# A change to a kernel

A Trainium2 kernel in raw Bass. Each change is traced through the code before it is run; then its result is given, and at the end why.

## The inputs

From the reference program:

~~~python
D_MODEL = 1024
BATCH = 1
SEQ = 512
DEPTH = 2
DEC_BATCH = 1
DEC_SEQ = 64
PAST_LEN = 256
CHUNK = 64
Q_BLOCK = 128
N_HEADS = 8
Q_LORA = 256
KV_LORA = 128
NOPE_DIM = 64
ROPE_DIM = 32
V_DIM = 64
QK_DIM = NOPE_DIM + ROPE_DIM
ATTN_W = N_HEADS * V_DIM
POOL_W = D_MODEL - ATTN_W
POOL_WINDOWS = (2, 4, 8, 16)
POOL_GROUPS = len(POOL_WINDOWS)
POOL_GC = POOL_W // POOL_GROUPS
POOL_HIST = max(POOL_WINDOWS) - 1
IN_W = Q_LORA + KV_LORA + ROPE_DIM + POOL_W
MIX_W = ATTN_W + POOL_W
D_FF = 128 * ((8 * D_MODEL // 3 + 127) // 128)
N_EXPERTS = 8
TOP_K = 2
D_EXPERT = D_FF // 2
N_DENSE = (DEPTH + 1) // 2
N_MOE = DEPTH // 2
ROPE_THETA = 10000.0
EPS = 1e-6
ATTN_SCALE = QK_DIM ** -0.5
NEG_INF = -1e30
kernel_name = 'hymba_mla_pool_stream_step'
~~~

The reference program's inputs, by name, type and shape:

~~~text
x_prompt: float32 [1, 512, 1024]
x_sample: float32 [1, 64, 1024]
c_prompt: float32 [1, 1024]
c_sample: float32 [1, 1024]
cache_ckv: float32 [2, 1, 256, 128]
cache_krope: float32 [2, 1, 256, 32]
state_pool: float32 [2, 1, 15, 512]
g_mix: float32 [2, 1024]
g_ffn: float32 [2, 1024]
w_ada: float32 [2, 1024, 6144]
b_ada: float32 [2, 6144]
w_in: float32 [2, 1024, 928]
g_q_lat: float32 [2, 256]
g_kv_lat: float32 [2, 128]
w_uq: float32 [2, 256, 768]
w_ukv: float32 [2, 128, 1024]
g_qn_nope: float32 [2, 64]
g_qn_rope: float32 [2, 32]
g_kn_nope: float32 [2, 64]
g_kn_rope: float32 [2, 32]
w_pool: float32 [2, 4, 128, 128]
pool_scale: float32 [2, 512]
w_out: float32 [2, 1024, 1024]
w_ffn_gate: float32 [1, 1024, 2816]
w_ffn_up: float32 [1, 1024, 2816]
w_ffn_down: float32 [1, 2816, 1024]
w_router: float32 [1, 1024, 8]
b_router: float32 [1, 8]
w_exp_gate: float32 [1, 8, 1024, 1408]
w_exp_up: float32 [1, 8, 1024, 1408]
w_exp_down: float32 [1, 8, 1408, 1024]
~~~

## The kernel

This version passes the check below. Parts that the changes do not touch are left out, as marked.

~~~python
from contextlib import ExitStack
import concourse.bass as bass
from concourse import mybir
ALU = mybir.AluOpType
ACT = mybir.ActivationFunctionType
F32 = mybir.dt.float32
U32 = mybir.dt.uint32
F32R = mybir.dt.float32r
AX = mybir.AxisListType
P = 128
D = 1024
KD = D // P
T_P, T_S = 512, 64
T = T_P + T_S
HALF = T // 2
DEPTH = 2
PAST = 256
CHUNK = 64
NH = 8
Q_LORA, KV_LORA = 256, 128
NOPE, ROPE, VD = 64, 32, 64
QK = NOPE + ROPE
LAT = Q_LORA + KV_LORA + ROPE
POOL_G = 4
HIST = 15
N_EXP = 8
F_EXP = 1408
KF = F_EXP // P
W_GU = F_EXP // 4
W_DN = D // 4
GRP_T = 3
# ... lines 32 to 41 left out
N_DENSE_PARTS = 2
EPS = 1e-6
SCALE = QK ** -0.5
NEG = -1e30
TILES = [(t * P, min(P, T - t * P)) for t in range((T + P - 1) // P)]
KEYS = T_P + PAST + T_S
KTILES = [(t * P, min(P, KEYS - t * P)) for t in range((KEYS + P - 1) // P)]
NT, NKT = len(TILES), len(KTILES)
EXT = HIST + T_P + HIST + T_S
S_AT = HIST + T_P
SLOTS = 5
SLOT = 2 * KF * P
ADA_W = 256
ADA_PARTS = KD // 2
ADA_JOBS = 6 * DEPTH
EXP_N = KF + KD // 2
UNITS = [(i, h) for i in range(NT) for h in range(NH)]
# ... lines 59 to 77 stand in the diff
        def sb(name, shape, dt=F32):
            return ctx.enter_context(nc.sbuf_tensor(name, shape, dt))
        def sem(name):
            return ctx.enter_context(nc.semaphore(name))
        PS = ctx.enter_context(nc.psum_tensor("PS", [P, 8, 512], F32))
        big = sb("big", [P, SLOTS * SLOT + KD * T])
        ring = big[:, 0:SLOTS * SLOT].rearrange("p (s n) -> p s n", s=SLOTS)
        x = sb("x", [P, KD, T])
        hT = big[:, SLOTS * SLOT:].rearrange("p (k t) -> p k t", k=KD)
        dT = hT[:, 4:8, :]
# ... lines 88 to 93 left out
        ident = sb("ident", [P, P])
        ones = sb("ones", [P, P])
        eps = sb("eps", [P, 1])
        cs = sb("cs", [P, 2, NT, ROPE])
        ptab = sb("ptab", [P, POOL_G, 16])
        gmix = sb("gmix", [P, DEPTH, 2, KD])
        glat = sb("glat", [P, DEPTH, 3])
        g96 = sb("g96", [QK, DEPTH, 2])
        grow = sb("grow", [P, DEPTH, 2, ROPE])
        pscale = sb("pscale", [P, DEPTH, POOL_G])
        wr = sb("wr", [P, KD, N_EXP])
# ... lines 105 to 109 left out
        iota8 = sb("iota8", [P, N_EXP])
# ... lines 111 to 123 left out
        before = sb("before", [P, P])
# ... lines 125 to 128 left out
        zeros = sb("zeros", [P, D // 8])
        mixer_only = ctx.enter_context(ExitStack())
        def msb(name, shape, dt=F32):
            return mixer_only.enter_context(nc.sbuf_tensor(name, shape, dt))
        work = msb("work", [P, NH * (T + KEYS) + NKT * 512])
# ... lines 134 to 139 stand in the diff
        win = msb("win", [P, 2, EXT])
        rstd = msb("rstd", [P, T])
        tok = msb("tok", [P, 2, NH * QK])
        sq = msb("sq", [P, 2, NH * QK])
        ropeA = msb("ropeA", [P, NH, ROPE])
        ropeB = msb("ropeB", [P, NH, ROPE])
        ropeX = msb("ropeX", [P, NH, ROPE])
        kr = msb("kr", [P, NKT, ROPE])
# ... lines 148 to 156 left out
        bada = msb("bada", [P, DEPTH, 48])
        wpool = msb("wpool", [P, POOL_G * P])
# ... lines 159 to 178 left out
        rows4 = rest[:, 0:4 * D].rearrange("p (t n) -> p t n", t=4)
        hg = rest[:, GRP_T * F_EXP:GRP_T * (F_EXP + D)].rearrange("p (t n) -> p t n", t=GRP_T)
        const_in, x_in = sem("const_in"), sem("x_in")
        past_in = sem("past_in")
        out_sem = sem("stored")
        slot_full = [sem(f"slot_full{i}") for i in range(SLOTS)]
        setup = sem("setup")
# ... lines 186 to 191 stand in the diff
        rinv_done, rb_done = sem("rinv_done"), sem("rb_done")
        h_prompt, h_sample = sem("h_prompt"), sem("h_sample")
        z_done, z_stat, zn_done, lat_T, lat_done = sem("z_done"), sem("z_stat"), sem("zn_done"), sem("lat_T"), sem("lat_done")
        kr_done = sem("kr_done")
        u_done, u_copied, win_done, d_done, pool_done, pool_copied = (
            sem("u_done"), sem("u_copied"), sem("win_done"), sem("d_done"), sem("pool_done"), sem("pool_copied"))
        qk_done, qk_sq, qk_sum, qk_rms, qk_norm, krc_done, qk_T, qk_copied = (
            sem("qk_done"), sem("qk_sq"), sem("qk_sum"), sem("qk_rms"), sem("qk_norm"), sem("krc_done"), sem("qk_T"), sem("qk_copied"))
        v_copied = sem("v_copied")
        s_done, max_done, exp_done, pT_done, pT_copied, pv_done, o_scaled, o_T, o_copied = (
            sem("s_done"), sem("max_done"), sem("exp_done"), sem("pT_done"), sem("pT_copied"), sem("pv_done"), sem("o_scaled"),
            sem("o_T"), sem("o_copied"))
        mask_in = sem("mask_in")
        y_done, x_done = sem("y_done"), sem("x_done")
        silu_done, mid_done, acc_done = (
            sem("silu_done"), sem("mid_done"), sem("acc_done"))
        h_split_hi, h_split_lo, dw_split_hi, dw_split_lo, mid_split_hi, mid_split_lo, dense_unit = (
            sem("h_split_hi"), sem("h_split_lo"), sem("dw_split_hi"), sem("dw_split_lo"), sem("mid_split_hi"), sem("mid_split_lo"),
            sem("dense_unit"))
# ... lines 211 to 225 left out
        y_dst = nc.dram_tensor("y_slots", ((N_LIST - 1) * GRP, D), F32, kind="Internal").ap()
# ... lines 227 to 235 left out
        def dense_half(u):
            if u < 2 * KF:
                return u // 2, u % 2 * D, D
            m, j = (u - 2 * KF) // 2, u % 2
            return KF + m // 2, (m % 2) * KF * P + j * 6 * P, (KF - 6 if j else 6) * P
        def half(m, j):
            if m < 8:
# ... lines 243 to 251 stand in the diff
                self.eng, self.s, self.n = eng, s, 0
            def step(self, ins):
                ins.then_inc(self.s, 1)
# ... lines 255 to 258 left out
        def _(sp):
            def ffn_release(e, c):
                return dw_split_lo, e * DENSE_UNITS + (2 * c + 2 if c < KF else 2 * KF + 4 * (c - KF) + 4)
            def released(kind, n):
                if kind == "ada":
                    return ada_done, n + 1
# ... lines 265 to 271 stand in the diff
                    return ffn_release(n // EXP_N, n % EXP_N)
                return y_done, KD * n + 2 * int(kind[1]) + 2
            def fill(kind, n, src, width):
                if PREVIOUS[kind, n] is not None:
                    sp.wait_ge(*released(*PREVIOUS[kind, n]))
                s_ = SLOT_OF[kind, n]
                sp.dma_start(ring[:, s_, 0:width], src).then_inc(slot_full[s_], 16)
# ... lines 279 to 286 stand in the diff
            def store_caches(l):
                sp.wait_ge(lat_done, NT * (l + 1))
                sp.dma_start(o["ckv"][l, :, 0:T_P], ckvT[:, 0:T_P]).then_inc(out_sem, 16)
                sp.dma_start(o["ckv"][l, :, T_P:T], ckvT[:, T_P + PAST:KEYS]).then_inc(out_sem, 16)
                sp.wait_ge(kr_done, NT * (l + 1))
                sp.dma_start(o["krope"][l, :, 0:4, :], kr[:, 0:4, :]).then_inc(out_sem, 16)
                sp.dma_start(o["krope"][l, 0:T_S, 4, :], kr[0:T_S, NKT - 1, :]).then_inc(out_sem, 16)
                sp.wait_ge(u_copied, POOL_G * 3 * (l + 1))
                sp.dma_start(o["pool"][l, :, :, 0, :], uE[:, :, S_AT - HIST:S_AT]).then_inc(out_sem, 16)
                sp.dma_start(o["pool"][l, :, :, 1, :], uE[:, :, EXT - HIST:EXT]).then_inc(out_sem, 16)
            sp.dma_start(cT[:], d["c"]).then_inc(c_in, 16)
# ... lines 298 to 306 stand in the diff
                sp.dma_start(g96[0:NOPE, l, :], d["g_nope"][l]).then_inc(const_in, 16)
                for j in range(2):
                    sp.dma_start(grow[:, l, j, :], d["g_rope"][l, j].partition_broadcast(P)).then_inc(const_in, 16)
            sp.dma_start(br[:], d["b_router"].partition_broadcast(P)).then_inc(const_in, 16)
            sp.dma_start(wpool[:], d["w_pool"][0]).then_inc(const_in, 16)
            for j in range(2):
                sp.dma_start(kr[:, 4 + j, :], d["krope"][0, j]).then_inc(past_in, 16)
# ... lines 314 to 327 stand in the diff
            for e in range(N_DENSE_PARTS):
                for c in range(EXP_N):
                    fill("dense", e * EXP_N + c, d["w_gu"][e, c] if c < KF else d["w_dn"][e, c - KF], 2 * D if c < KF else SLOT)
            fill_projections(1)
            sp.wait_ge(acc_done, KD * N_DENSE_PARTS + 1)
            sp.wait_ge(qk_copied, 2 * QKT)
            sp.wait_ge(out_sem, 16 * 6)
            for b in range(2):
                sp.dma_start(kr[:, 4 + b, :], d["krope"][1, b]).then_inc(past_in, 16)
            sp.dma_start(ckvT[:, T_P:T_P + PAST], d["ckv"][1]).then_inc(past_in, 16)
            sp.dma_start(work[QK:QKM, 0:NH * (T + KEYS)], d["chunk_mask"]).then_inc(mask_in, 16)
            sp.dma_start(wpool[:], d["w_pool"][1]).then_inc(wpool_in, 16)
            sp.wait_ge(d_done, 4)
            sp.dma_start(uE[:, :, S_AT:S_AT + HIST], d["hist"][1]).then_inc(past_in, 16)
# ... lines 342 to 379 left out
        def _(pe):
            def have(kind, n):
                pe.wait_ge(slot_full[SLOT_OF[kind, n]], 16 * FILL_OF[kind, n])
                return SLOT_OF[kind, n]
# ... lines 384 to 414 left out
            def ada_here(l, stage, i):
                if l == 0:
                    for kind, n in ADA_AT.get((stage, i), ()):
                        if kind == "chunk":
                            ada_chunk(n)
                        else:
                            ada_turn(n)
            def mixer(l):
                def latents(t):
                    at, n = TILES[t]
                    if at + n > T_P:
                        pe.wait_ge(h_sample, KD * (2 * l + 1))
                    if t >= 2:
# ... lines 428 to 436 stand in the diff
                    mm.then_inc(z_done, 1)
                def latents_turn(t):
# ... lines 439 to 442 left out
                    for b in range(3):
                        mm = pe.transpose(PS[:, 2 + t % 2, b * P:b * P + n], tok[0:n, t % 2, b * P:(b + 1) * P], ident[0:n, 0:n])
                    mm.then_inc(lat_T, 1)
                for t in range(NT):
# ... lines 447 to 466 stand in the diff
                pe.wait_ge(lat_done, NT * (l + 1))
                pe.wait_ge(kr_done, NT * (l + 1))
# ... lines 469 to 476 stand in the diff
                            pe.wait_ge(v_copied, NKT * l + j - NT - 1)
                    if j < NT:
                        at, n = TILES[j]
                        for h in range(2):
                            for k in range(2):
                                mm = pe.matmul(PS[0:n, b0 + h, 0:384], qlT[:, k, at:at + n], wq[:, k, h * 384:(h + 1) * 384],
                                               start=(k == 0), stop=(k == 1))
                    else:
                        at, n = KTILES[j - NT]
                        for h in range(2):
                            mm = pe.matmul(PS[0:n, b0 + h, :], ckvT[:, at:at + n], wk[:, h * 512:(h + 1) * 512], start=True, stop=True)
                    mm.then_inc(qk_done, 1)
                def heads_turn(j):
                    at, n = TILES[j] if j < NT else KTILES[j - NT]
                    pe.wait_ge(qk_norm, QKT * l + j + 1)
                    if j >= NT:
# ... lines 493 to 527 stand in the diff
                def scores(u):
                    i, h = UNITS[u]
                    at, n = TILES[i]
                    k0, nk = (0, at + P) if i < 4 else (T_P, PAST + T_S)
                    if u >= S_BUF:
                        pe.wait_ge(exp_done, U * l + u - S_BUF + 1)
# ... lines 534 to 536 left out
                def probs_turn(u):
                    i, h = UNITS[u]
                    n = TILES[i][1]
                    pe.wait_ge(exp_done, U * l + u + 1)
                    if u >= P_BUF:
                        pe.wait_ge(pT_copied, U * l + u - P_BUF + 1)
# ... lines 543 to 545 left out
                def values(u):
# ... lines 547 to 549 left out
                    if h == 0 and i >= 2:
                        pe.wait_ge(o_copied, NT * l + i - 1)
# ... lines 552 to 562 left out
                for u in range(U + 3):
                    if u < U:
                        scores(u)
                    if 2 <= u < U + 2:
                        probs_turn(u - 2)
                    if u >= 3:
                        values(u - 3)
# ... lines 570 to 585 stand in the diff
                    for u in range(DENSE_UNITS):
                        pe.wait_ge(dw_split_lo, e * DENSE_UNITS + u + 1)
# ... lines 588 to 731 left out
        def _(act):
# ... lines 733 to 750 left out
            def norm(n):
                l, which = n // 2, n % 2
                if which == 1:
                    squares(n)
                act.wait_ge(ms_done, n + 1)
                act.activation(rms[:, 0, :], PS[0:NORM_T, 6, 0:NORM_N], ACT.Sqrt, bias=eps[0:NORM_T, :], scale=1.0 / D).then_inc(rms_done, 1)
                act.wait_ge(mod_done, 6 * l + 3 * which + 2)
                act.wait_ge(amod_done, n + 1)
                for k in range(KD):
                    act.wait_ge(hn_done, KD * n + k + 1)
                    act.activation(hT[:, k, 0:T_P], hT[:, k, 0:T_P], ACT.Identity, bias=mod[:, l, 24 * which + k, 0:1],
                                   scale=amod[:, l, which, k, 0:1]).then_inc(h_prompt, 1)
            def ada_rows(job):
                act.wait_ge(ada_done, ADA_PARTS * (job + 1))
                if job:
                    act.wait_ge(modT_done, job)
                act.copy(modrow[:], PS[:, 7, 0:ADA_W]).then_inc(row_done, 1)
            def ada_here(l, stage, i):
                if l == 0:
                    for kind, n in ADA_AT.get((stage, i), ()):
                        if kind == "chunk" and n % ADA_PARTS == ADA_PARTS - 1:
                            ada_rows(n // ADA_PARTS)
            def mixer(l):
                for t, (at, n) in enumerate(TILES):
                    act.wait_ge(z_done, NT * l + t + 1)
                    if t >= 2 or l > 0:
                        act.wait_ge(kr_done, NT * l + t - 1)
                    b = t % 2
                    for j, (c0, w) in enumerate(((0, Q_LORA), (Q_LORA, KV_LORA), (Q_LORA + KV_LORA, ROPE))):
                        chain.step(act.activation(sq[0:n, b, c0:c0 + w], PS[0:n, b, c0:c0 + w], ACT.Square,
                                                  scale=float(w) ** -0.5, accum_out=stat[0:n, b, j:j + 1]))
                    chain.sync()
# ... lines 783 to 800 stand in the diff
                    act.wait_ge(qk_done, QKT * l + j + 1)
                    if j >= 2:
                        act.wait_ge(qk_sum, QKT * l + j - 1)
                    if j < NT:
                        act.activation(sq[0:n, j % 2, :].rearrange("p (h n) -> p h n", h=2), PS[0:n, b0:b0 + 2, 0:384],
                                       ACT.Square).then_inc(qk_sq, 1)
                    else:
                        act.activation(sq[0:n, j % 2, 0:512], PS[0:n, b0, :], ACT.Square).then_inc(qk_sq, 1)
                        act.copy(V[0:n, j - NT, :], PS[0:n, b0 + 1, :]).then_inc(v_copied, 1)
                    act.wait_ge(qk_sum, QKT * l + j + 1)
                    chain.step(act.activation(rst[0:n, j % 2, 0:8], stat[0:n, j % 2, 0:8], ACT.Sqrt, bias=eps[0:n, :], scale=1.0 / NOPE))
                    act.activation(rst[0:n, j % 2, 8:16], stat[0:n, j % 2, 8:16], ACT.Sqrt, bias=eps[0:n, :],
# ... lines 813 to 824 stand in the diff
                    at, n = TILES[i]
                    act.wait_ge(o_T, NT * l + i + 1)
                    act.copy(hT[:, 0:4, at:at + n], PS[:, O_BANK[i % 2], :].rearrange("p (b t) -> p b t", b=4)[:, :, 0:n]).then_inc(o_copied, 1)
                for u in range(U):
                    i, h = UNITS[u]
                    at, n = TILES[i]
                    nk = at + P if i < 4 else PAST + T_S
                    act.wait_ge(max_done, U * l + u + 1)
                    if u >= S_BUF:
                        act.wait_ge(pT_done, U * l + u - S_BUF + 1)
                    if h == 0 and i >= 2:
                        act.wait_ge(o_scaled, NT * l + i - 1)
                    act.activation(prob[0:n, u % S_BUF, 0:nk], PS[0:n, u % S_BUF, 0:nk], ACT.Exp, bias=nmax[0:n, u % S_BUF:u % S_BUF + 1],
                                   accum_out=psumr[0:n, i % 2, h:h + 1]).then_inc(exp_done, 1)
# ... lines 839 to 844 stand in the diff
                kat = at if t < 4 else T_P + PAST
                act.wait_ge(lat_T, NT * l + t + 1)
                for b in range(2):
                    chain.step(act.activation(qlT[:, b, at:at + n], PS[:, 2 + t % 2, b * P:b * P + n], ACT.Copy, scale=glat[:, l, b:b + 1]))
                if l == 1 and t == 0:
                    act.wait_ge(out_sem, 16 * 6)
                act.activation(ckvT[:, kat:kat + n], PS[:, 2 + t % 2, 2 * P:2 * P + n], ACT.Copy, scale=glat[:, l, 2:3]).then_inc(lat_done, 1)
            def heads_out(l, j):
                at, n = TILES[j] if j < NT else KTILES[j - NT]
# ... lines 854 to 860 stand in the diff
                act.wait_ge(h_prompt, KD * (2 * l + 2))
                for k in range(KD):
                    act.wait_ge(h_sample, KD * (2 * l + 1) + k + 1)
                    act.copy(h_hi[:, k, :], hT[:, k, :]).then_inc(h_split_hi, 1)
                act.wait_ge(out_sem, 16 * 6)
                with act.Fori(0, N_DENSE_PARTS) as e:
                    def split(u):
                        c, a, w = dense_half(u)
                        s_ = SLOT_OF["dense", c]
                        act.wait_ge(slot_full[s_], (e * (EXP_N // SLOTS) + FILL_OF["dense", c]) * 16)
                        act.wait_ge(dense_unit, e * DENSE_UNITS + u + 1)
                        act.copy(dw_hi[:, u % 2, 0:w], ring[:, s_, a:a + w]).then_inc(dw_split_hi, 1)
                    split(0)
                    for u in range(DENSE_UNITS):
                        if u + 1 < DENSE_UNITS:
                            split(u + 1)
                        if u < 2 * KF and u % 2 == 1:
                            c, b0 = u // 2, 4 * (u // 2 % 2)
# ... lines 879 to 937 left out
            def experts():
                for u in range(3):
                    split_unit(0, u)
                for t, (at, n) in enumerate(TILES):
# ... lines 942 to 944 left out
                    b0 = 2 + 2 * (t % 2)
                    act.copy(rows4[0:n, t % 2, :].rearrange("p (b n) -> p b n", b=2), PS[0:n, b0:b0 + 2, :]).then_inc(rows_copied, 1)
# ... lines 947 to 956 left out
            act.activation(scT[:, :, 0:2], cT[:], ACT.Silu).then_inc(silu_c, 1)
            act.wait_ge(setup, 1)
# ... lines 959 to 968 stand in the diff
        @block.vector
        def _(dve):
# ... lines 971 to 983 left out
            def norm(n):
                dve.wait_ge(rms_done, n + 1)
                dve.reciprocal(rms[:, 1, :], rms[:, 0, :]).then_inc(rinv_done, 1)
                dve.wait_ge(rb_done, n + 1)
                for k in range(KD):
                    dve.tensor_tensor(hT[:, k, :].rearrange("p (h t) -> p h t", h=2), x[:, k, :].rearrange("p (h t) -> p h t", h=2),
                                      PS[:, 6:8, 0:HALF], ALU.mult).then_inc(hn_done, 1)
# ... lines 991 to 1002 left out
            def ada_here(l, stage, i):
                if l == 0:
                    for kind, n in ADA_AT.get((stage, i), ()):
                        if kind == "turn":
                            modulation(n)
# ... lines 1008 to 1013 left out
            def rotate(dst, src, tab, t, n, heads):
# ... lines 1015 to 1018 left out
                chain.step(dve.tensor_tensor(A, src, cos, ALU.mult))
                chain.step(dve.tensor_tensor(B[:, :, 0:hr], src[:, :, hr:ROPE], sin[:, :, 0:hr], ALU.mult))
                chain.step(dve.tensor_tensor(B[:, :, hr:ROPE], src[:, :, 0:hr], sin[:, :, hr:ROPE], ALU.mult))
# ... lines 1022 to 1028 stand in the diff
                    chain.step(dve.reciprocal(rst[0:n, b, 0:3], rst[0:n, b, 0:3]))
                    chain.sync()
                    if t >= 2:
                        dve.wait_ge(lat_T, NT * l + t - 1)
                    chain.step(dve.tensor_scalar(tok[0:n, b, 0:Q_LORA], PS[0:n, b, 0:Q_LORA], rst[0:n, b, 0:1], None, ALU.mult))
                    dve.tensor_scalar(tok[0:n, b, Q_LORA:Q_LORA + KV_LORA], PS[0:n, b, Q_LORA:Q_LORA + KV_LORA], rst[0:n, b, 1:2],
                                      None, ALU.mult).then_inc(zn_done, 1)
# ... lines 1036 to 1048 stand in the diff
                    dve.wait_ge(win_done, POOL_G * l + b + 1)
                    s = win[:, b % 2, :]
                    chain.step(dve.scalar_tensor_tensor(out=dT[:, b, 0:T_P], in0=s[:, HIST:S_AT], scalar=1.0 / w, in1=uE[:, b, HIST:S_AT],
                                                        op0=ALU.mult, op1=ALU.subtract))
                    dve.scalar_tensor_tensor(out=dT[:, b, T_P:T], in0=s[:, S_AT + HIST:EXT], scalar=1.0 / w, in1=uE[:, b, S_AT + HIST:EXT],
                                             op0=ALU.mult, op1=ALU.subtract).then_inc(d_done, 1)
                for j in range(QKT):
                    n = TILES[j][1] if j < NT else KTILES[j - NT][1]
                    b, b0 = j % 2, Q_BANK[j % 2]
                    dve.wait_ge(qk_sq, QKT * l + j + 1)
                    if j >= 2:
                        dve.wait_ge(qk_T, 2 * (QKT * l + j - 1))
                    if j < NT:
                        heads = sq[0:n, b, :].rearrange("p (h c) -> p h c", h=NH)
                        chain.step(dve.tensor_reduce(stat[0:n, b, 0:8], heads[:, :, 0:NOPE], AX.X, ALU.add))
                        dve.tensor_reduce(stat[0:n, b, 8:16], heads[:, :, NOPE:QK], AX.X, ALU.add).then_inc(qk_sum, 1)
# ... lines 1065 to 1072 left out
                    if j < NT:
                        for g in range(2):
                            src = PS[0:n, b0 + g, 0:384].rearrange("p (h c) -> p h c", h=4)
# ... lines 1076 to 1086 left out
                U = len(UNITS)
# ... lines 1088 to 1094 left out
                def copy_probs(u):
# ... lines 1096 to 1100 left out
                    src, dst = PS[:, S_BUF + u % P_BUF, :], probT[:, u % P_BUF, :]
                    if i < 4:
                        w = (i + 1) * P
                        dve.tensor_copy(dst[:, 0:w], src[:, 0:w]).then_inc(pT_copied, 1)
                    else:
                        v = lambda b, n_, lo, hi: b[0:n_, lo * P:hi * P].rearrange("p (b t) -> p b t", t=P)[:, :, 0:n]
                        chain.step(dve.tensor_copy(v(dst, P, 0, 2), v(src, P, 0, 2)))
                        dve.tensor_copy(v(dst, T_S, 2, 3), v(src, T_S, 2, 3)).then_inc(pT_copied, 1)
                def outputs_scale(i):
                    n = TILES[i][1]
                    dve.wait_ge(exp_done, U * l + NH * (i + 1))
                    chain.step(dve.reciprocal(rinv[0:n, :], psumr[0:n, i % 2, :]))
                    chain.sync()
                    dve.wait_ge(pv_done, U * l + NH * (i + 1))
                    if i >= 1:
                        dve.wait_ge(o_T, NT * l + i)
                    dve.tensor_tensor(otok[0:n, :].rearrange("p (h v) -> p h v", h=NH), PS[0:n, O_BANK[i % 2], :].rearrange("p (h v) -> p h v", h=NH),
                                      rinv[0:n, :].unsqueeze(2).to_broadcast([n, NH, VD]), ALU.mult).then_inc(o_scaled, 1)
                for u in range(U + 3):
                    if u < U:
                        largest(u)
                    if 2 <= u < U + 2:
# ... lines 1123 to 1128 stand in the diff
                    dve.wait_ge(y_done, KD * l + m + 1)
                    add_gated(2 * (m % 3), l, m, 16, x_done)
                    if m:
# ... lines 1132 to 1276 left out
            def ffn(l):
# ... lines 1278 to 1280 left out
                with dve.Fori(0, N_DENSE_PARTS) as e:
# ... lines 1282 to 1284 left out
                        dve.tensor_tensor(dw_lo[:, u % 2, 0:w], ring[:, SLOT_OF["dense", c], a:a + w], dw_hi[:, u % 2, 0:w].bitcast(F32),
                                          ALU.subtract).then_inc(dw_split_lo, 1)
                    split(0)
                    for u in range(DENSE_UNITS + 1):
                        turned = 2 <= u <= 2 * KF and u % 2 == 0
                        if turned:
                            c, b0 = u // 2 - 1, 4 * ((u // 2 - 1) % 2)
                            dve.wait_ge(silu_done, e * KF + c + 1)
                            dve.wait_ge(dense_unit, e * DENSE_UNITS + 2 * c + 4)
                            dve.tensor_tensor(mid[:, c % 2, :].rearrange("p (h t) -> p h t", h=2), sg[:, c % 2, :].rearrange("p (h t) -> p h t", h=2),
                                              PS[:, b0 + 2:b0 + 4, 0:HALF], ALU.mult).then_inc(mid_done, 1)
# ... lines 1296 to 1307 left out
                dve.memset(uE[:, :, 0:HIST], 0.0).then_inc(setup, 1)
            dve.memset(scT[:], 0.0).then_inc(c_cleared, 1)
            dve.memset(ones[:], 1.0).then_inc(acc_done, 1)
# ... lines 1311 to 1326 stand in the diff
        @block.gpsimd
        def _(pool):
            chain = Chain(pool, pool_chain)
            def tables(l):
                if l:
                    pool.wait_ge(qk_norm, QKT)
                hr = ROPE // 2
                for j, tab in enumerate((qtab, ktab)):
                    for half, lo, hi in ((0, 0, ROPE), (1, 0, hr), (1, hr, ROPE)):
                        ga, gb = (lo, hi) if half == 0 else (hr - lo, hr - lo + hr)
                        pool.tensor_tensor(tab[:, half, :, lo:hi], cs[:, half, :, lo:hi],
                                           grow[:, l, j, ga:gb].unsqueeze(1).to_broadcast([P, NT, hi - lo]), ALU.mult).then_inc(tab_done, 1)
            def norm(n):
                l, which = n // 2, n % 2
                pool.wait_ge(mod_done, 6 * l + 3 * which + 2)
                pool.wait_ge(amod_done, n + 1)
                for k in range(KD):
                    pool.wait_ge(hn_done, KD * n + k + 1)
                    pool.tensor_scalar(hT[:, k, T_P:T], hT[:, k, T_P:T], amod[:, l, which, k, 1:2], mod[:, l, 24 * which + k, 1:2],
                                       ALU.mult, ALU.add).then_inc(h_sample, 1)
            def windows(l):
                pool.wait_ge(setup, l + 1)
                pool.wait_ge(past_in, 64 * (l + 1))
                for b in range(POOL_G):
                    pool.wait_ge(u_copied, 3 * (POOL_G * l + b + 1))
                    if b >= 1 or l:
                        pool.wait_ge(d_done, POOL_G * l + b)
                    src = uE[:, b, :]
                    for i in range(b + 1):
                        dst = win[:, (b + b - i) % 2, :]
# ... lines 1357 to 1360 left out
                        src = dst
                    pool.tensor_tensor(src[:, HIST:HIST + 16], src[:, HIST:HIST + 16], ptab[:, b, :], ALU.mult).then_inc(win_done, 1)
            def rope_keys(l):
                for j in range(NKT):
                    n = KTILES[j][1]
                    jj = j + NT
                    pool.wait_ge(qk_T, 2 * (QKT * l + jj - 1))
                    rows = tok[0:n, jj % 2, :].rearrange("p (h c) -> p h c", h=NH)
                    pool.tensor_copy(rows[:, :, NOPE:QK], kr[0:n, j:j + 1, :].to_broadcast([n, NH, ROPE])).then_inc(krc_done, 1)
            pool.memset(zeros[:], 0.0).then_inc(zero_set, 1)
# ... lines 1371 to 1382 stand in the diff
            pool.wait_ge(pos_done, 1)
            for k in range(2):
                for t, (at, n) in enumerate(TILES):
# ... lines 1386 to 1400 left out
            with pool.Fori(0, pool.value_load(tab[0:1, 13:14], min_val=N_EXP, max_val=N_EXP + MAX_OVER)) as i:
                pool.wait_ge(g_T, (i + 1) * GRP_T)
                n = gather(i + 1)
                dst = y_dst.rearrange("(g t p) n -> g p t n", t=GRP_T, p=P)[bass.ds(i, 1)].rearrange("a p t n -> (a p) t n")
# ... lines 1405 to 1419 left out
def constants():
# ... lines 1421 to 1425 left out
    cs = np.stack([np.concatenate([c, c], 1), np.concatenate([-s, s], 1)]).astype(np.float32)
    cs = cs.reshape(2, NT, P, ROPE).transpose(2, 0, 1, 3)
    ptab = np.ones((P, POOL_G, 16), np.float32)
# ... lines 1429 to 1431 left out
    iota8 = np.tile(np.arange(N_EXP, dtype=np.float32), (P, 1))
    p = np.arange(P)
    before = (p[:, None] < p[None, :]).astype(np.float32)
# ... lines 1435 to 1444 left out
def kernel(**inp):
# ... lines 1446 to 1453 left out
    w_lat = w_in[..., :LAT].transpose(0, 2, 1, 3)
# ... lines 1455 to 1511 left out
~~~

## The check

Each version is built for the chip and then run in the instruction-level simulator with its race detector on. The run must end, and the outputs must be finite and agree with the reference within bounds. A version can fail by a data race, a semaphore race, a deadlock, NaN or inf, wrong values, a read of memory that it has not written, or a refusal by the build. The simulator fills memory that was never written with NaN and refuses most reads of bytes that still belong to an earlier tile.

## Change 1, to the kernel above

~~~diff
--- before.py
+++ after.py
@@ -59,19 +59,24 @@
 MASKS = T_P // P
 QKM = QK + MASKS
 S_BUF, P_BUF = 3, 2
-CHUNKS = [("ada", n, n % SLOTS) for n in range(2 * ADA_PARTS)]
-CHUNKS += [("t0", 0, 3), ("t1", 0, 4), ("u0", 0, 0), ("u1", 0, 1), ("q", 0, 2)]
-CHUNKS += [("ada", n, (3, 4, 0, 1)[n % 4]) for n in range(2 * ADA_PARTS, ADA_JOBS * ADA_PARTS)]
-CHUNKS += [("o0", 0, 2), ("o1", 0, 3), ("o2", 0, 4), ("o3", 0, 0)]
-CHUNKS += [("dense", e * EXP_N + c, (c + 1) % SLOTS) for e in range(N_DENSE_PARTS) for c in range(EXP_N)]
-CHUNKS += [("t0", 1, 1), ("t1", 1, 2), ("u0", 1, 3), ("u1", 1, 4), ("q", 1, 0), ("o0", 1, 1), ("o1", 1, 2), ("o2", 1, 3), ("o3", 1, 4)]
+def ada_slot(n):
+    return n % SLOTS if n < 2 * ADA_PARTS else 1 + n % (2 if n < 20 else 3 if n < 30 else 4)
+CHUNKS = [("ada", n, ada_slot(n)) for n in range(2 * ADA_PARTS)]
+CHUNKS += [("u0", 0, 3), ("u1", 0, 4), ("q", 0, 0)]
+CHUNKS += [("ada", n, ada_slot(n)) for n in range(2 * ADA_PARTS, ADA_JOBS * ADA_PARTS)]
+CHUNKS += [("o0", 0, 0), ("o1", 0, 1), ("o2", 0, 2), ("o3", 0, 3)]
+CHUNKS += [("dense", e * EXP_N + c, (c + 4) % SLOTS) for e in range(N_DENSE_PARTS) for c in range(EXP_N)]
+CHUNKS += [("t0", 1, 4), ("t1", 1, 0), ("u0", 1, 1), ("u1", 1, 2), ("q", 1, 3), ("o0", 1, 4), ("o1", 1, 0), ("o2", 1, 1), ("o3", 1, 2)]
 SLOT_OF = {(kind, n): s for kind, n, s in CHUNKS}
 FILL_OF = {(kind, n): [x[2] for x in CHUNKS[:i + 1]].count(s) for i, (kind, n, s) in enumerate(CHUNKS)}
 PREVIOUS = {(kind, n): next(((k, m) for k, m, r in reversed(CHUNKS[:i]) if r == s), None) for i, (kind, n, s) in enumerate(CHUNKS)}
 EVENTS = [e for n in range(2 * ADA_PARTS, ADA_JOBS * ADA_PARTS)
           for e in ([("chunk", n), ("turn", n // ADA_PARTS)] if n % ADA_PARTS == ADA_PARTS - 1 else [("chunk", n)])]
-STEPS = [("u", 2), ("u", 2), ("u", 3)] + [("q", j) for j in range(NT + NKT)]
-STEPS += [("a", u) for u in range(len(UNITS)) if u % 8 < 7]
+STEPS = [("t", t) for t in range(1, NT)] + [("q", j // 2) for j in range(2 * (NT + NKT))]
+STEPS += [("a", u) for u in range(len(UNITS)) if u % 8 < 5]
+U_AT = {j: i for i, j in enumerate((0, 1, 3, 4, 6, 7, 9, 10))}
+U_COPIES = (1, 2, 1, 2, 1, 2, 1, 2)
+DIFF_AT = {u: b for b, u in enumerate((8, 14, 20, 26))}
 ADA_AT = {step: [e for e, at in zip(EVENTS, STEPS) if at == step] for step in STEPS}
 def build(nc, d, o):
     with ExitStack() as ctx:
@@ -134,6 +139,7 @@
         qT = work[0:QKM, 0:NH * T].rearrange("p (h t) -> p h t", h=NH)
         kT = work[0:QKM, NH * T:NH * (T + KEYS)].rearrange("p (h t) -> p h t", h=NH)
         V = work[:, NH * (T + KEYS):].rearrange("p (t n) -> p t n", t=NKT)
+        w_lat = work[:, NH * (T + KEYS):NH * (T + KEYS) + KD * LAT]
         qlT = msb("qlT", [P, 2, T])
         ckvT = msb("ckvT", [P, KEYS])
         uE = msb("uE", [P, POOL_G, EXT])
@@ -186,6 +192,7 @@
         gains_set = sem("gains_set")
         silu_c = sem("silu_c")
         ada_done, row_done, modT_done, mod_done, amod_done = sem("ada_done"), sem("row_done"), sem("modT_done"), sem("mod_done"), sem("amod_done")
+        lat_in, mod_in = [sem("lat_in0"), sem("lat_in1")], sem("mod_in")
         c_in, c_cleared, wpool_in = sem("c_in"), sem("c_cleared"), sem("wpool_in")
         tab_done = sem("tab_done")
         squared, ssum_done, ms_done, rms_done, hn_done = sem("squared"), sem("ssum_done"), sem("ms_done"), sem("rms_done"), sem("hn_done")
@@ -243,9 +250,9 @@
                 return j * 4 * W_GU, 4 * W_GU
             return j * 6 * W_DN, (6 - j) * W_DN
         ROUNDS = [0, 1, 2, 2 + N_DENSE_PARTS, 3 + N_DENSE_PARTS]
-        U_BANK, Q_BANK, O_BANK = (4, 0, 4, 0), (2, 0), (5, 6)
+        U_BANK, Q_BANK, O_BANK, POOL_BANK = 6, (2, 0), (5, 6), (1, 2, 0, 7)
         QKT = NT + NKT
-        CONSTS = 19
+        CONSTS = 17
         block = ctx.enter_context(nc.Block())
         class Chain:
             def __init__(self, eng, s):
@@ -265,7 +272,7 @@
                 if kind in ("t0", "t1"):
                     return z_done, NT * (n + 1)
                 if kind in ("u0", "u1"):
-                    return u_done, POOL_G * n + 2 * int(kind[1]) + 2
+                    return u_done, 2 * POOL_G * n + 4 * int(kind[1]) + 4
                 if kind == "q":
                     return qk_done, QKT * (n + 1)
                 if kind == "dense":
@@ -279,8 +286,9 @@
             def fill_ada(n):
                 fill("ada", n, d["ada"][n // ADA_PARTS, n % ADA_PARTS], 2 * D)
             def fill_projections(l):
-                fill("t0", l, d["w_t0"][l], 4 * LAT)
-                fill("t1", l, d["w_t1"][l], 4 * LAT)
+                if l:
+                    fill("t0", l, d["w_t0"][l], 4 * LAT)
+                    fill("t1", l, d["w_t1"][l], 4 * LAT)
                 fill("u0", l, d["w_u"][l, 0], 2 * D)
                 fill("u1", l, d["w_u"][l, 1], 2 * D)
                 fill("q", l, d["w_q"][l], 2 * NH * QK + 2 * 512)
@@ -298,9 +306,14 @@
             sp.dma_start(ident[:], d["ident"]).then_inc(c_in, 16)
             for n in range(SLOTS):
                 fill_ada(n)
+            for dst, src in ((bada, "b_ada"), (gmix, "g_norm")):
+                sp.dma_start(dst[:], d[src]).then_inc(mod_in, 16)
             sp.dma_start(x[:], d["x"]).then_inc(x_in, 16)
-            for dst, src in ((cs, "cs"), (ptab, "ptab"), (bada, "b_ada"), (gmix, "g_norm"),
-                             (glat, "g_lat"), (pscale, "pool_scale"), (wr, "w_router"), (iota8, "iota8"),
+            for n in range(SLOTS, 2 * ADA_PARTS):
+                fill_ada(n)
+            for q in range(2):
+                sp.dma_start(w_lat[:, 4 * LAT * q:4 * LAT * (q + 1)], d[f"w_t{q}"][0]).then_inc(lat_in[q], 16)
+            for dst, src in ((cs, "cs"), (ptab, "ptab"), (glat, "g_lat"), (pscale, "pool_scale"), (wr, "w_router"), (iota8, "iota8"),
                              (before, "before"), (econst, "econst"), (tok_id, "tok_id")):
                 sp.dma_start(dst[:], d[src]).then_inc(const_in, 16)
             for l in range(DEPTH):
@@ -314,14 +327,11 @@
             sp.dma_start(ckvT[:, T_P:T_P + PAST], d["ckv"][0]).then_inc(past_in, 16)
             sp.dma_start(uE[:, :, S_AT:S_AT + HIST], d["hist"][0]).then_inc(past_in, 16)
             sp.dma_start(work[QK:QKM, 0:NH * (T + KEYS)], d["chunk_mask"]).then_inc(mask_in, 16)
-            for n in range(SLOTS, 2 * ADA_PARTS):
-                fill_ada(n)
             fill_projections(0)
             for n in range(2 * ADA_PARTS, ADA_JOBS * ADA_PARTS):
                 fill_ada(n)
-                if n == 2 * ADA_PARTS + 3:
+                if n == ADA_AT["a", 2][0][1] + 3:
                     store_caches(0)
-                if n == ADA_AT["a", 0][0][1] + 3:
                     fill("o0", 0, d["w_o"][0, 0], 2 * D)
             for j in range(1, 4):
                 fill(f"o{j}", 0, d["w_o"][0, j], 2 * D)
@@ -428,9 +438,12 @@
                         pe.wait_ge(kr_done, NT * l + t - 1)
                     for k in range(KD):
                         kind = f"t{k // 4}"
-                        w = ring[:, SLOT_OF[kind, l], (k % 4) * LAT:(k % 4 + 1) * LAT]
+                        w = ring[:, SLOT_OF[kind, l], (k % 4) * LAT:(k % 4 + 1) * LAT] if l else w_lat[:, k * LAT:(k + 1) * LAT]
                         if t == 0 and k % 4 == 0:
-                            have(kind, l)
+                            if l:
+                                have(kind, l)
+                            else:
+                                pe.wait_ge(lat_in[k // 4], 16)
                         if t == 0:
                             pe.wait_ge(h_prompt, KD * 2 * l + k + 1)
                         mm = pe.matmul(PS[0:n, t % 2, 0:LAT], hT[:, k, at:at + n], w, start=(k == 0), stop=(k == KD - 1))
@@ -447,20 +460,19 @@
                     latents(t)
                     if t >= 1:
                         latents_turn(t - 1)
+                    ada_here(l, "t", t)
                 latents_turn(NT - 1)
                 pe.wait_ge(hn_done, KD * (2 * l + 1))
-                for b in range(POOL_G):
+                def pool_rows(i):
+                    b, h = i // 2, i % 2
                     s = have(f"u{b // 2}", l)
-                    if b == 1:
-                        pe.wait_ge(kr_done, NT * (l + 1))
-                    if b >= 2:
-                        pe.wait_ge(u_copied, 3 * (POOL_G * l + b - 1))
-                    for h in range(2):
-                        for k in range(KD):
-                            mm = pe.matmul(PS[:, U_BANK[b] + h, 0:HALF], ring[:, s, (b % 2) * D + k * P:(b % 2) * D + (k + 1) * P],
-                                           hT[:, k, h * HALF:(h + 1) * HALF], start=(k == 0), stop=(k == KD - 1))
+                    if i:
+                        pe.wait_ge(u_copied, 3 * POOL_G * l + sum(U_COPIES[:i]))
+                    for k in range(KD):
+                        mm = pe.matmul(PS[:, U_BANK, 0:HALF], ring[:, s, (b % 2) * D + k * P:(b % 2) * D + (k + 1) * P],
+                                       hT[:, k, h * HALF:(h + 1) * HALF], start=(k == 0), stop=(k == KD - 1))
                     mm.then_inc(u_done, 1)
-                    ada_here(l, "u", b)
+                pool_rows(0)
                 s = have("q", l)
                 wq = ring[:, s, 0:2 * NH * QK].rearrange("p (k n) -> p k n", k=2)
                 wk = ring[:, s, 2 * NH * QK:2 * NH * QK + 1024]
@@ -469,8 +481,6 @@
                 pe.wait_ge(past_in, 64 * (l + 1))
                 def project(j):
                     b0 = Q_BANK[j % 2]
-                    if j == 1:
-                        pe.wait_ge(u_copied, 3 * POOL_G * (l + 1))
                     if j >= 2:
                         pe.wait_ge(qk_norm, QKT * l + j - 1)
                         if j >= NT + 2:
@@ -493,35 +503,33 @@
                         pe.wait_ge(krc_done, NKT * l + j - NT + 1)
                     for h in range(2):
                         half_ = 2 * j + h
-                        if half_ >= 3:
-                            pe.wait_ge(qk_copied, 2 * QKT * l + half_ - 2)
-                        else:
-                            pe.wait_ge(u_copied, 3 * POOL_G * (l + 1))
+                        if half_ >= 2:
+                            pe.wait_ge(qk_copied, 2 * QKT * l + half_ - 1)
                         for q in range(4):
                             c = 4 * h + q
-                            mm = pe.transpose(PS[0:QK, 4 + half_ % 3, q * P:q * P + n], tok[0:n, j % 2, c * QK:(c + 1) * QK], ident[0:n, 0:n])
+                            mm = pe.transpose(PS[0:QK, 4 + half_ % 2, q * P:q * P + n], tok[0:n, j % 2, c * QK:(c + 1) * QK], ident[0:n, 0:n])
                         mm.then_inc(qk_T, 1)
                 for j in range(QKT):
                     project(j)
                     if j >= 1:
                         heads_turn(j - 1)
+                    if j and j in U_AT:
+                        pool_rows(U_AT[j])
                     ada_here(l, "q", j)
                 heads_turn(QKT - 1)
                 pe.wait_ge(qk_copied, 2 * QKT * (l + 1))
                 pe.wait_ge(v_copied, NKT * (l + 1))
-                if l == 1:
-                    pe.wait_ge(wpool_in, 16)
-                else:
-                    pe.wait_ge(const_in, 16 * CONSTS)
-                for b in range(POOL_G):
+                def pool_groups(i):
+                    b, h = i // 2, i % 2
                     pe.wait_ge(d_done, POOL_G * l + b + 1)
-                    if b >= 2:
-                        pe.wait_ge(pool_copied, POOL_G * l + b - 1)
-                    for h in range(2):
-                        mm = pe.matmul(PS[:, U_BANK[b] + h, 0:HALF], wpool[:, b * P:(b + 1) * P],
-                                       dT[:, b, h * HALF:(h + 1) * HALF], start=True, stop=True)
-                    mm.then_inc(pool_done, 1)
-                pe.wait_ge(pool_copied, POOL_G * (l + 1))
+                    if i == 0:
+                        pe.wait_ge(exp_done, U * (l + 1))
+                        pe.wait_ge(*((wpool_in, 16) if l else (const_in, 16 * CONSTS)))
+                        pe.wait_ge(mod_done, ADA_JOBS)
+                    if i >= len(POOL_BANK):
+                        pe.wait_ge(pool_copied, 2 * POOL_G * l + i - len(POOL_BANK) + 1)
+                    pe.matmul(PS[:, POOL_BANK[i % 4], 0:HALF], wpool[:, b * P:(b + 1) * P], dT[:, b, h * HALF:(h + 1) * HALF],
+                              start=True, stop=True).then_inc(pool_done, 1)
                 U = len(UNITS)
                 pe.wait_ge(mask_in, 16 * (l + 1))
                 pe.wait_ge(v_copied, NKT * (l + 1))
@@ -570,16 +578,22 @@
                     if u >= NH + 4 and (u - 4) % NH == 0:
                         outputs_turn((u - 4) // NH - 1)
                     ada_here(l, "a", u)
+                    if u >= U:
+                        for i in range(4 * (u - U), min(4 * (u - U) + 4, 2 * POOL_G)):
+                            pool_groups(i)
                 outputs_turn(NT - 1)
-                pe.wait_ge(o_copied, NT * (l + 1))
+                pe.wait_ge(pool_copied, 2 * POOL_G * (l + 1))
                 for m in range(KD):
                     s = have(f"o{m // 2}", l)
                     if m >= 3:
                         pe.wait_ge(x_done, KD * l + m - 2)
                     for h in range(2):
-                        for k in range(KD):
+                        for q in range(KD):
+                            k = (q + 4) % KD
+                            if m == 0 and h == 0 and q == 4:
+                                pe.wait_ge(o_copied, NT * (l + 1))
                             mm = pe.matmul(PS[:, 2 * (m % 3) + h, 0:HALF], ring[:, s, (m % 2) * D + k * P:(m % 2) * D + (k + 1) * P],
-                                           hT[:, k, h * HALF:(h + 1) * HALF], start=(k == 0), stop=(k == KD - 1))
+                                           hT[:, k, h * HALF:(h + 1) * HALF], start=(q == 0), stop=(q == KD - 1))
                     mm.then_inc(y_done, 1)
             def ffn(l):
                 with pe.Fori(0, N_DENSE_PARTS) as e:
@@ -783,18 +797,21 @@
                     act.activation(rst[0:n, b, 0:3], stat[0:n, b, 0:3], ACT.Sqrt, bias=eps[0:n, :]).then_inc(z_stat, 1)
                     if t >= 1:
                         latents_out(l, t - 1)
+                    ada_here(l, "t", t)
                 latents_out(l, NT - 1)
-                for b in range(POOL_G):
-                    act.wait_ge(u_done, POOL_G * l + b + 1)
-                    if b == 0:
-                        act.wait_ge(win_done, POOL_G * l) if l else None
-                        act.wait_ge(d_done, POOL_G * l) if l else None
-                        act.wait_ge(out_sem, 16 * 6 * l) if l else None
-                    b0 = U_BANK[b]
-                    act.copy(uE[:, b, HIST:HIST + HALF], PS[:, b0, 0:HALF]).then_inc(u_copied, 1)
-                    act.copy(uE[:, b, HIST + HALF:HIST + T_P], PS[:, b0 + 1, 0:T_P - HALF]).then_inc(u_copied, 1)
-                    act.copy(uE[:, b, S_AT + HIST:EXT], PS[:, b0 + 1, T_P - HALF:HALF]).then_inc(u_copied, 1)
-                    ada_here(l, "u", b)
+                def pool_rows(i):
+                    b, h = i // 2, i % 2
+                    act.wait_ge(u_done, 2 * POOL_G * l + i + 1)
+                    if l and i == 0:
+                        act.wait_ge(win_done, POOL_G * l)
+                        act.wait_ge(d_done, POOL_G * l)
+                        act.wait_ge(out_sem, 16 * 6 * l)
+                    if h == 0:
+                        act.copy(uE[:, b, HIST:HIST + HALF], PS[:, U_BANK, 0:HALF]).then_inc(u_copied, 1)
+                    else:
+                        act.copy(uE[:, b, HIST + HALF:HIST + T_P], PS[:, U_BANK, 0:T_P - HALF]).then_inc(u_copied, 1)
+                        act.copy(uE[:, b, S_AT + HIST:EXT], PS[:, U_BANK, T_P - HALF:HALF]).then_inc(u_copied, 1)
+                pool_rows(0)
                 for j in range(QKT):
                     n = TILES[j][1] if j < NT else KTILES[j - NT][1]
                     b0 = Q_BANK[j % 2]
@@ -813,12 +830,14 @@
                                    scale=1.0 / ROPE).then_inc(qk_rms, 1)
                     if j >= 1:
                         heads_out(l, j - 1)
+                    if j and j in U_AT:
+                        pool_rows(U_AT[j])
                     ada_here(l, "q", j)
                 heads_out(l, QKT - 1)
-                for b in range(POOL_G):
-                    act.wait_ge(pool_done, POOL_G * l + b + 1)
-                    b0 = U_BANK[b]
-                    act.activation(hT[:, 4 + b, :].rearrange("p (h t) -> p h t", h=2), PS[:, b0:b0 + 2, 0:HALF], ACT.Copy,
+                def pool_groups(i):
+                    b, h = i // 2, i % 2
+                    act.wait_ge(pool_done, 2 * POOL_G * l + i + 1)
+                    act.activation(hT[:, 4 + b, h * HALF:(h + 1) * HALF], PS[:, POOL_BANK[i % 4], 0:HALF], ACT.Copy,
                                    scale=pscale[:, l, b:b + 1]).then_inc(pool_copied, 1)
                 U = len(UNITS)
                 def outputs(i):
@@ -839,6 +858,8 @@
                     if u >= NH + 5 and (u - 5) % NH == 0:
                         outputs((u - 5) // NH - 1)
                     ada_here(l, "a", u)
+                for i in range(2 * POOL_G):
+                    pool_groups(i)
                 outputs(NT - 1)
             def latents_out(l, t):
                 at, n = TILES[t]
@@ -854,7 +875,7 @@
                 dst = (qT if j < NT else kT)[0:QK, :, at:at + n]
                 for h in range(2):
                     act.wait_ge(qk_T, 2 * (QKT * l + j) + h + 1)
-                    src = PS[0:QK, 4 + (2 * j + h) % 3, :].rearrange("p (b t) -> p b t", b=4)[:, :, 0:n]
+                    src = PS[0:QK, 4 + (2 * j + h) % 2, :].rearrange("p (b t) -> p b t", b=4)[:, :, 0:n]
                     act.activation(dst[:, 4 * h:4 * h + 4, :], src, ACT.Copy,
                                    scale=g96[:, l, (0 if j < NT else 1):(1 if j < NT else 2)]).then_inc(qk_copied, 1)
             def ffn(l):
@@ -959,10 +980,11 @@
             ada_rows(0)
             squares(0)
             ada_rows(1)
-            act.wait_ge(const_in, 16 * CONSTS)
-            act.wait_ge(gains_set, 2)
             for l in range(DEPTH):
                 norm(2 * l)
+                if l == 0:
+                    act.wait_ge(const_in, 16 * CONSTS)
+                    act.wait_ge(gains_set, 2)
                 mixer(l)
                 norm(2 * l + 1)
                 ffn(l) if l == 0 else experts()
@@ -1022,7 +1044,6 @@
                 chain.sync()
                 return dve.tensor_tensor(dst, A, B, ALU.add)
             def mixer(l):
-                dve.wait_ge(tab_done, 6 * (l + 1))
                 for t, (at, n) in enumerate(TILES):
                     b = t % 2
                     dve.wait_ge(z_stat, NT * l + t + 1)
@@ -1036,13 +1057,14 @@
                     chain.step(dve.tensor_scalar(ropeX[0:n, 0, :], PS[0:n, b, Q_LORA + KV_LORA:LAT], rst[0:n, b, 2:3], None, ALU.mult))
                     chain.sync()
                     kt = t if t < 4 else NKT - 1
+                    if t == 0:
+                        dve.wait_ge(tab_done, 6 * (l + 1))
                     if l == 1 and t == 0:
                         dve.wait_ge(out_sem, 16 * 6)
                         dve.wait_ge(krc_done, NKT)
                     rotate(kr[0:n, kt:kt + 1, :], ropeX[0:n, 0:1, :], ktab, t, n, 1).then_inc(kr_done, 1)
-                for b in range(POOL_G):
-                    ada_here(l, "u", b)
-                for b in range(POOL_G):
+                    ada_here(l, "t", t)
+                def pool_diff(b):
                     if b == 0:
                         dve.wait_ge(u_copied, 3 * POOL_G * (l + 1))
                     w = 2 << b
@@ -1123,6 +1145,8 @@
                         copy_probs(u - 2)
                     if u >= NH + 3 and (u - 3) % NH == 0:
                         outputs_scale((u - 3) // NH - 1)
+                    if u in DIFF_AT:
+                        pool_diff(DIFF_AT[u])
                     ada_here(l, "a", u)
                 outputs_scale(NT - 1)
                 for m in range(KD):
@@ -1311,16 +1335,18 @@
             dve.memset(logit[:], 0.0).then_inc(dense_unit, 2)
             dve.memset(uE[:, :, 0:HIST], 0.0)
             dve.memset(eps[:], EPS).then_inc(setup, 1)
-            dve.wait_ge(const_in, 16 * CONSTS)
-            dve.memset(g96[NOPE:QK, :, :], 1.0).then_inc(gains_set, 1)
-            dve.wait_ge(gains_set, 1)
-            dve.tensor_scalar(g96[:, :, 0], g96[:, :, 0], SCALE, None, ALU.mult).then_inc(gains_set, 1)
+            dve.wait_ge(mod_in, 32)
             modulation(0)
             for m in range(KD):
                 sum_squares(0, m)
             modulation(1)
             for l in range(DEPTH):
                 norm(2 * l)
+                if l == 0:
+                    dve.wait_ge(const_in, 16 * CONSTS)
+                    dve.memset(g96[NOPE:QK, :, :], 1.0).then_inc(gains_set, 1)
+                    dve.wait_ge(gains_set, 1)
+                    dve.tensor_scalar(g96[:, :, 0], g96[:, :, 0], SCALE, None, ALU.mult).then_inc(gains_set, 1)
                 mixer(l)
                 norm(2 * l + 1)
                 ffn(l) if l == 0 else experts()
@@ -1371,12 +1397,13 @@
             pool.memset(lists[:], 0.0).then_inc(zero_set, 1)
             pool.wait_ge(zero_set, 2)
             pool.dma_start(list_dst.rearrange("(g p) o -> g (p o)", p=P), lists[:]).then_inc(y_stored, 16)
-            pool.wait_ge(const_in, 16 * CONSTS)
             for l in range(DEPTH):
+                norm(2 * l)
+                if l == 0:
+                    pool.wait_ge(const_in, 16 * CONSTS)
                 tables(l)
-                norm(2 * l)
+                rope_keys(l)
                 windows(l)
-                rope_keys(l)
                 norm(2 * l + 1)
             pool.wait_ge(y_cleared, 16)
             pool.wait_ge(y_stored, 16)
~~~

### Trace

1. Hunks in order.
- Tables: `ada_slot`, `CHUNKS` without t0/t1 of layer 0, new `STEPS`, `U_AT`, `U_COPIES`, `DIFF_AT`.
- `w_lat` names part of `work`, the bytes of `V`. New semaphores `lat_in0/1`, `mod_in`.
- `U_BANK` = 6, `POOL_BANK` = (1,2,0,7), `CONSTS` 17, `u_done` counted per half.
- SP: order of DMAs, place of `store_caches(0)`.
- PE: latents from `w_lat`, `pool_rows` inside the q loop, head transposes in banks 4/5, `pool_groups` after the attention, output projection with k rotated.
- ACT, DVE, Pool: matching moves. `const_in` waits come after `norm(0)`. Pool runs `rope_keys` before `windows`.

2. Counts. const_in now has 9 listed DMAs, 3 per layer (6), `br` and `wpool`: 17, equal to `CONSTS`. `mod_in` gets two DMAs and DVE waits for 32, the full count. The Trainium skill's DMA page warns that a partial count can be met early when DMAs in flight share a semaphore. `lat_in[q]` has one DMA each, wait 16.

3. Does `w_lat` fit, and is it free? NKT is 7, so V has 3584 columns; KD*LAT = 3328. The mask DMA writes columns below `NH * (T + KEYS)`. V is first written by ACT after `qk_done` of j = 5, which PE raises after all latents. Disjoint or ordered.

4. Events. NT = 5, so t1..t4 take chunks 8..11. q0 takes turn 2 and chunk 12, q2 takes 15 and turn 3, q5 takes turn 4 and 20, q11 takes 29 and 30. a0 takes 31, a1 turn 7, a2 chunk 32, and a32/a33 take 47 and turn 11. There are 50 events and 53 steps, so none is lost. The DVE `ada_here` of the q loop and the bodies of `ada_chunk`/`ada_turn` are left out. Whether a chunk right behind a turn waits for DVE's read of bank 7 rests on those lines.

5. Can SP block on a fill? u0 takes slot 3 after ada 3, u1 slot 4 after ada 4, q slot 0 after ada 5. Ada 8 is slot 1 after 6. Ada 20 is slot 3 after u0: wait u_done 4, raised by `pool_rows(3)` at j = 4, and the chunk is wanted at q5. Ada 31 is slot 4 after u1: u_done 8, at j = 10, wanted at a0. Ada 30 is slot 3 after 29: both sit in q11, 29 first. After fill 35 (needs ada_done 32, at a0) come `store_caches(0)` and o0, waiting lat_done, kr_done, u_copied 12 and qk_done 12, all reached by the end of the q phase. Nothing circular.

6. Later slots. o1, o2, o3 follow ada 44, 45, 46. Dense 0 takes slot 4 after 47. The slot (c + 4) % SLOTS depends on c alone, so `SLOT_OF["dense", c]` serves both trips, and EXP_N = 15 is 0 mod 5, so ACT's 3 fills per trip hold. The last dense chunk is in slot 3, and t0 of layer 1 continues at 4. The experts' own loads are left out.

7. Startup. Fills 5..7 now precede `w_lat` and the constants; they need ada_done 1..3. DVE's `modulation(0)` needs `b_ada` and `g_norm`, issued before them. `x` is also before them. ACT's `norm(0)` uses eps (setup waited), mod and amod. glat, pscale and g96 are read after ACT's later const_in and gains_set waits. Pool waits const_in before `tables`. No early reader is visible.

8. Bank 7 at t1: chunk 8 now runs ahead of `pe.wait_ge(hn_done, ...)`, while DVE's norm reads banks 6 and 7. Could they meet? At t = 0 PE waits h_prompt up to k = 7, and ACT raises that only after `act.wait_ge(hn_done, KD * n + k + 1)` with value 8. All norm reads have ended by then.

9. Bank 6 in `pool_rows`. Waits for i = 1, 2, 3, 7 are 1, 3, 4, 10. ACT adds 1 for the first half and 2 for the second, total 12. Each wait covers exactly the earlier copies. PE does `project(j)`, `heads_turn(j-1)`, then the rows; ACT does `heads_out(j-1)`, then the copy. The orders match, so neither starves.

10. Removed u_copied waits. `project(1)` writes banks 0/1, last read by latent code; PE has waited kr_done and lat_done. Transposes: half_ 2 waits qk_copied 1, half_ 23 waits 22, each the copy two halves back, right for two banks. ACT reads with the same `% 2`.

11. Bank 6 is then `O_BANK[1]`, written at unit 8, and the last `pool_rows` copy had no direct PE wait. PE waits `qk_copied` 24; the final heads_out follows that copy on ACT, a strict FIFO. DVE's `pool_diff(0)` at u = 8 also waits u_copied 12, before the pT_copied that values(8) needs. Closed twice.

12. dT is hT[4:8]. Do `pool_diff` writes hit hT while rows read it? u_copied 12 implies every row matmul is complete. ACT writes hT[0:4] only after its own u_done waits.

13. Pool. `rope_keys` reads `kr` with no past_in wait in front. It waits qk_T 8 first, and PE passed kr_done and past_in before `project(0)`. `windows` b = 1 waits d_done 1 from u = 8, and DVE's diff 0 needs only win_done 1. u = 14, 20, 26 go on likewise. In layer 1 `tables` follows qk_norm 12, and DVE waits tab_done 12 before its first rotate. The hist DMA needs d_done 4, already met.

14. `pool_groups`. At u = 40, i = 0..3 use banks 1, 2, 0, 7. exp_done 40 frees the score banks, mod_done 12 frees bank 7 (last turn at a33). At u = 41, i = 4..7 wait pool_copied 1..4. ACT has left its unit loop by then: unit 39 needs only max_done 40 and pT_done 37, and its outputs(3) at u = 37 needs the turn at 36. ACT's write covers the half whose matmul raised pool_done; the other half's matmul reads other columns. No data race.

15. Output projection. k runs 4..7, 0..3. pool_copied 8 is waited first, which also frees banks 0 and 1. o_copied is waited at q = 4 before hT[0:4] is read, and start is on q = 0, stop on q = 7. Banks 4/5 come at m = 2, after o_copied. The sum has the same terms.

16. Pool copies are one bank wide each, 288 fp32 columns. The two-bank ACT read is gone. Operands are legal.

17. Weighing: no fault shows in the printed lines. The riskiest new access is bank 6 shared by rows and attention output, closed by `qk_copied` and by DVE's `u_copied` wait. What remains open is the unseen bank 7 guard in `ada_chunk`. The forecast is a pass.

Verdict before the run: it passes the check (chance of passing: 82 in 100).

### Result

The version passed the check. It also gave the right result on a Trainium2 chip.

## Why change 1 passed

A near version failed with a semaphore race:

~~~text
SemaphoreRace: PE (I-725) waits for semaphore $117 lat_in >= 16, which can be met by SP (I-68) (incremented it to 16) and also by SP (I-69) (incremented it to 32): on hardware the wait may pass after either.
~~~

From that version to this one:

~~~diff
--- before.py
+++ after.py
@@ -193,5 +193,5 @@
         silu_c = sem("silu_c")
         ada_done, row_done, modT_done, mod_done, amod_done = sem("ada_done"), sem("row_done"), sem("modT_done"), sem("mod_done"), sem("amod_done")
-        lat_in, mod_in = sem("lat_in"), sem("mod_in")
+        lat_in, mod_in = [sem("lat_in0"), sem("lat_in1")], sem("mod_in")
         c_in, c_cleared, wpool_in = sem("c_in"), sem("c_cleared"), sem("wpool_in")
         tab_done = sem("tab_done")
@@ -313,5 +313,5 @@
                 fill_ada(n)
             for q in range(2):
-                sp.dma_start(w_lat[:, 4 * LAT * q:4 * LAT * (q + 1)], d[f"w_t{q}"][0]).then_inc(lat_in, 16)
+                sp.dma_start(w_lat[:, 4 * LAT * q:4 * LAT * (q + 1)], d[f"w_t{q}"][0]).then_inc(lat_in[q], 16)
             for dst, src in ((cs, "cs"), (ptab, "ptab"), (glat, "g_lat"), (pscale, "pool_scale"), (wr, "w_router"), (iota8, "iota8"),
                              (before, "before"), (econst, "econst"), (tok_id, "tok_id")):
@@ -444,5 +444,5 @@
                                 have(kind, l)
                             else:
-                                pe.wait_ge(lat_in, 16 * (k // 4 + 1))
+                                pe.wait_ge(lat_in[k // 4], 16)
                         if t == 0:
                             pe.wait_ge(h_prompt, KD * 2 * l + k + 1)
~~~

The weights `w_t0` and `w_t1` of layer 0 no longer come through ring slots. Two DMAs put them in `w_lat`, and PE reads the first half from k = 0 and the second from k = 4. The easiest break is telling which half has landed.

The near version counted both DMAs on one `lat_in` and waited for `16 * (k // 4 + 1)`. Its message says the wait for 16 can be met by SP (I-68) or by SP (I-69). The DMA skill page gives the chip's side: each SDMA engine adds its own 1, so two DMAs in flight on one semaphore can fill a count of 16 before the first has fully landed, and DMAs from one queue are not ordered in completion. PE could then multiply by bytes not yet written.

Here `lat_in` is `[sem("lat_in0"), sem("lat_in1")]`, each DMA has `then_inc(lat_in[q], 16)`, and PE has `pe.wait_ge(lat_in[k // 4], 16)`. Only one DMA can meet each wait. `mod_in` may stay shared, since its wait for 32 is the full count of two DMAs.

The storage is safe too: 3328 columns fit in V's 3584, and ACT first writes V after `qk_done` of j = 5, behind the latent matmuls.

The trace in hindsight. The forecast was right. Step 2 decided it: "`lat_in[q]` has one DMA each, wait 16" is the point on which the near version failed, though the last step ranked bank 6 as riskier. Step 13 is false in "DVE's diff 0 needs only win_done 1": `pool_diff` also waits `u_copied` for 3 * 4 = 12 when b is 0, as step 11 itself says. The recounts hold: 17 constants, 50 events in 53 steps, `u_copied` waits 1, 3, 4, 10. Step 4's doubt about bank 7 inside `ada_chunk` rested on left-out lines; the simulator's pass found no race there, and the chip run adds only a right result. Steps 6 and 11 also leaned on unseen lines, for the experts' loads and the wait inside `values`.

To carry over. When weights move from ring slots to direct DMAs that are consumed in parts, check that each partial wait can be met by one DMA alone; a shared semaphore is sound only where each DMA that a wait does not count is ordered after that wait or after the DMAs that it counts, as when the wait is for the full count of all its DMAs.
